# A change to a kernel

A Trainium2 kernel in raw Bass. Each change is traced through the code before it is run; then its result is given, and at the end why.

## The inputs

From the reference program:

~~~python
D_MODEL = 1024
BATCH = 1
SEQ = 256
DEPTH = 2
GRID_W = 64
CTX_LEN = 256
NA_HEADS = 8
NA_HEAD_DIM = 64
NA_WIDTH = NA_HEADS * NA_HEAD_DIM
NA_KR_MAX = 8
NA_KC = 16
SC_WIDTH = D_MODEL - NA_WIDTH
SC_CONV_W = 3
IN_WIDTH = 3 * NA_WIDTH + 3 * SC_WIDTH
CONF_CONV_W = 31
N_EXPERTS = 16
N_GROUPS = 4
EXPERTS_PER_GROUP = N_EXPERTS // N_GROUPS
TOP_K = 2
EXPERT_FF = 512
N_EVEN = (DEPTH + 1) // 2
N_ODD = DEPTH // 2
EPS = 1e-6
kernel_name = "hybrid_natten_shortconv_conformer_grouped_moe_dit"
SPLITS = [NA_WIDTH, 2 * NA_WIDTH, 3 * NA_WIDTH, 3 * NA_WIDTH + SC_WIDTH, 3 * NA_WIDTH + 2 * SC_WIDTH]
_drawn_inputs = setup_inputs
def setup_inputs(seed: int = 0) -> dict:
    key = jax.random.key(seed)
    ks = iter(jax.random.split(key, 32))
    nrm = lambda shape, s: jax.random.normal(next(ks), shape, jnp.float32) * s
    d = D_MODEL
    return {
        "x": nrm((BATCH, SEQ, d), 1.0),
        "c": nrm((BATCH, d), 1.0),
        "ctx": nrm((BATCH, CTX_LEN, d), 1.0),
        "c_ctx": nrm((d,), 1.0),
        "norm1_g": 1.0 + nrm((DEPTH, d), 0.02),
        "norm2_g": 1.0 + nrm((DEPTH, d), 0.02),
        "w_mod": nrm((DEPTH, d, 6 * d), 0.5 * d ** -0.5),
        "b_mod": nrm((DEPTH, 6 * d), 0.02),
        "na_w_in": nrm((N_EVEN, d, IN_WIDTH), d ** -0.5),
        "na_rpb": nrm((N_EVEN, NA_HEADS, 2 * NA_KR_MAX - 1, 2 * NA_KC - 1), 0.02),
        "sc_conv_w": nrm((N_EVEN, SC_CONV_W, SC_WIDTH), SC_CONV_W ** -0.5),
        "ab_w_out": nrm((N_EVEN, d, d), d ** -0.5),
        "cf_pw1_w": nrm((N_ODD, d, 2 * d), d ** -0.5),
        "cf_pw1_b": nrm((N_ODD, 2 * d), 0.02),
        "cf_dw_w": nrm((N_ODD, CONF_CONV_W, d), CONF_CONV_W ** -0.5),
        "cf_dw_b": nrm((N_ODD, d), 0.02),
        "cf_ln_g": 1.0 + nrm((N_ODD, d), 0.02),
        "cf_ln_b": nrm((N_ODD, d), 0.02),
        "cf_pw2_w": nrm((N_ODD, d, d), d ** -0.5),
        "cf_pw2_b": nrm((N_ODD, d), 0.02),
        "router_w": nrm((d, N_EXPERTS), d ** -0.5),
        "router_b": nrm((N_EXPERTS,), 0.01),
        "moe_w1": nrm((DEPTH, N_EXPERTS, d, EXPERT_FF), d ** -0.5),
        "moe_w3": nrm((DEPTH, N_EXPERTS, d, EXPERT_FF), d ** -0.5),
        "moe_w2": nrm((DEPTH, N_EXPERTS, EXPERT_FF, d), EXPERT_FF ** -0.5),
        "final_g": 1.0 + nrm((d,), 0.02),
    }
def setup_inputs(seed=0):
    import zlib
    import numpy as np
    out = dict(_drawn_inputs(seed))
    spreads = {}
    factors = {'na_rpb': 64.0,
     'cf_pw1_b': 5.407,
     'cf_ln_g': 16.992,
     'cf_ln_b': 7.218,
     'cf_pw2_b': 13.894,
     'final_g': 8.093}
    for name, (base, spread) in spreads.items():
        noise = np.random.default_rng([zlib.crc32(name.encode()), seed]).standard_normal(out[name].shape)
        drawn = base * np.exp(spread * noise) if base else spread * noise
        out[name] = __import__('jax').numpy.asarray(drawn.astype(out[name].dtype))
    for name, factor in factors.items():
        out[name] = (out[name] * factor).astype(out[name].dtype)
    return out
~~~

## The kernel

This version passes the check below. Parts that the changes do not touch are left out, as marked.

~~~python
from contextlib import ExitStack
import concourse.bass as bass
from concourse import mybir
F32 = mybir.dt.float32
F32R = mybir.dt.float32r
I32 = mybir.dt.int32
ALU = mybir.AluOpType
ACT = mybir.ActivationFunctionType
AX = mybir.AxisListType
P = 128
D = 1024
KC = D // P
# ... lines 13 to 18 left out
HEADS = 8
DH = 64
# ... lines 21 to 27 left out
PER_GROUP = EXPERTS // GROUPS
FF = 512
FC = FF // P
# ... lines 31 to 34 left out
UNIT = 1024
RAW = 8
SPL = 6
BLOCK = 256
DENSE = 2
# ... lines 40 to 45 stand in the diff
C_SLOT = C_ROW + TILES * P
C_MASK = C_SLOT + TILES
# ... lines 48 to 50 left out
C_STACK = C_OFF + PER_GROUP ** 2
C_TOK = C_STACK + QUAD
C_N = C_TOK + NT
R_C, R_CC, R_G, R_B, R_CONV, R_PW1, R_DWB, R_LNG, R_LNB = 0, 8, 16, 24, 40, 52, 68, 76, 84
R_N = 92
R_EARLY = R_CONV
# ... lines 57 to 60 left out
BA, BB, BC, BY, BT, BX = (0, 2), (1, 3), 3, 4, 6, 7
# ... lines 62 to 68 left out
def first_stream():
    out = []
    def mod(v):
        out.extend(("mod", v, k) for k in range(KC))
    def w(name, c0, width):
        for c in range(c0, c0 + width, BLOCK):
            out.extend(("w", name, c, h) for h in range(DENSE))
    def among(name_cols, mods_, per):
        m = [("mod", v, k) for v in mods_ for k in range(KC)]
        first = len(out)
        for name, c0, width in name_cols:
            w(name, c0, width)
        units = out[first:]
        del out[first:]
        for i, u in enumerate(units):
            here = int((i + 1) * per) - int(i * per)
            out.extend(m[:here])
            del m[:here]
            out.append(u)
        out.extend(m)
    mod(0)
# ... lines 90 to 101 stand in the diff
        pw1.extend(("w", "pw1", c, h) for h in range(DENSE))
        pw1.extend(("w", "pw1", D + c, h) for h in range(DENSE))
        pw2.extend(("w", "pw2", c, h) for h in range(DENSE))
    mod = lambda v: [("mod", v, k) for k in range(KC)]
    return mod(8) + pw1 + pw2[:SPL] + mod(9) + mod(10) + pw2[SPL:] + mod(11)
FIRST = first_stream()
SECOND = second_stream()
SECOND_U = len(FIRST) + GROUPS * W_GROUP
MOD_AT = [base + i for base, stream in ((0, FIRST), (SECOND_U, SECOND)) for i, u in enumerate(stream) if by_tensor(u)]
def tensor_count(u):
    return sum(m <= u for m in MOD_AT)
def done_count(u):
    return u + 1 - tensor_count(u)
W_IN = sum(u[0] == "w" and u[1] == "in" for u in FIRST)
W_FIRST = sum(u[0] == "w" for u in FIRST)
# ... lines 117 to 120 left out
SECOND_AT = [SECOND_U + i for i, u in enumerate(SECOND) if not by_tensor(u)]
assert W_GROUP % RAW == 0 and W_GROUP % SPL == 0
PER = {
# ... lines 124 to 147 left out
class Turn:
    def __init__(self, L, g, sems, spill=None, spill_raw=None, after=None):
        self.L, self.g, self.sems, self.spill, self.spill_raw, self.after = L, g, sems, spill, spill_raw, after or {}
    def wait(self, eng, name, k):
        if name in self.after:
            eng.wait_ge(self.sems[name], self.after[name] + k)
            return
        per, base = (f(self.L) for f in PER[name])
        if self.spill is None:
            eng.wait_ge(self.sems[name], self.g * per + (base + k))
        elif k <= 0:
            eng.wait_ge(self.sems[name], GROUPS * per + base + k)
        else:
            eng.wait_ge(self.spill[name], k)
    def sem(self, name):
        return (self.sems if self.spill is None else self.spill)[name]
    def loaded(self, eng, j):
        u = MOE_U[self.L] + j
        if self.spill is None:
            eng.wait_ge(self.sems["raw_in"][u % RAW], self.g * (16 * W_GROUP // RAW) + 16 * (u // RAW + 1))
        else:
            eng.wait_ge(self.spill_raw[u % RAW], 16 * (j // RAW + 1))
    def loaded_sem(self, j):
        u = MOE_U[self.L] + j
        return (self.sems["raw_in"] if self.spill is None else self.spill_raw)[u % RAW]
def program(nc, x, c, ctx, c_ctx, norm1_g, norm2_g, w_mod, b_mod, na_w_in, na_rpb, sc_conv_w, ab_w_out,
            cf_pw1_w, cf_pw1_b, cf_dw_w, cf_dw_b, cf_ln_g, cf_ln_b, cf_pw2_w, cf_pw2_b, router_w, router_b,
            moe_w1, moe_w3, moe_w2, final_g, consts, bias_scratch, mod_scratch, tok_scratch0, tok_scratch1, y_scratch0, y_scratch1, out):
    with ExitStack() as stack:
        def sb(name, shape, dt=F32):
            return stack.enter_context(nc.sbuf_tensor(name, shape, dt))
        def sem(name):
            return stack.enter_context(nc.semaphore(name))
        raw = sb("raw", [P, RAW, UNIT])
# ... lines 182 to 193 left out
        ones = sb("ones", [P, P])
# ... lines 195 to 201 left out
        pair = sb("pair", [P, KC, QUAD])
# ... lines 203 to 205 left out
        def at(name, shape, kb, dt=F32, base=None):
            n = 4
            for s in shape[1:]:
                n *= s
            where = (arena if base is None else base) + int(kb * 1024)
            assert base is not None or int(kb * 1024) + n <= room, (name, kb, room)
            return nc.alloc_sbuf_tensor_at(name, shape, dt, offset=where)
        hThi = at("hThi", [P, 2, KC, SEQ], 0, F32R)
        hTlo = at("hTlo", [P, 2, KC, SEQ], 16, F32R)
        hx = at("hx", [P, NT, D], 32)
# ... lines 216 to 227 stand in the diff
        klo = at("klo", [P, 4, SEQ + CTX], 24, F32R)
        qhi = at("qhi", [P, 4, SEQ], 48, F32R)
# ... lines 230 to 236 left out
        bias = at("bias", [P, HEADS, NT, SEQ], 2 * D * 4 / 1024, base=mods_at)
# ... lines 238 to 243 left out
        xglo = at("xglo", [P, KC, P], 20, F32R)
        silu = at("silu", [P, 2, FF], 24)
# ... lines 246 to 251 stand in the diff
        pick = at("pick", [P, NT, PICKS * P], 8)
        spread_of = at("spread_of", [P, PER_GROUP, SEQ], 46, F32R)
# ... lines 254 to 290 left out
        ps = stack.enter_context(nc.psum_tensor("ps", [P, 8, HALF], F32))
# ... lines 292 to 299 left out
        raw_in = [sem(f"raw_in{i}") for i in range(RAW)]
        w_rounded = sem("w_rounded")
        unit_done = sem("unit_done")
        tensor_unit = sem("tensor_unit")
        w_used = sem("w_used")
# ... lines 305 to 310 stand in the diff
        ones_set = sem("ones_set")
        rows_T = sem("rows_T")
# ... lines 313 to 321 left out
        early_rest = sem("early_rest")
# ... lines 323 to 329 left out
        proj = sem("proj")
        proj_taken = sem("proj_taken")
# ... lines 332 to 337 left out
        rpb_out = sem("rpb_out")
        bias_in = [sem(f"bias_in{h}") for h in range(HEADS)]
# ... lines 340 to 371 left out
        hidT_rounded = sem("hidT_rounded")
# ... lines 373 to 395 left out
        spill_raw = [sem(f"spill_raw_in{i}") for i in range(RAW)]
        sems = {"w_rounded": w_rounded, "w_used": w_used, "unit_done": unit_done, "xg_rounded": xg_rounded,
                "xg_rest": xg_rest, "silu_set": silu_set, "hid_set": hid_set, "hid_T": hid_T,
                "hidT_rounded": hidT_rounded, "hidT_rest": hidT_rest, "y_scaled": y_scaled, "y_rounded": y_rounded,
                "y_rest": y_rest, "scattered": scattered, "x_added": x_added, "raw_in": raw_in,
# ... lines 401 to 404 left out
        def wide_turn(i):
            return Turn(1, GROUPS - 1 + i, sems, after={n: v + i * ONE_WIDE[n] for n, v in AFTER_LOOP.items()})
# ... lines 407 to 412 left out
        def dense(tile, n, h=None):
# ... lines 414 to 419 stand in the diff
            which, value = TILE_END[n]
# ... lines 421 to 423 left out
        def _(eng):
            def free(u):
                if u >= RAW:
                    last = u - RAW
                    if last in MOD_AT:
                        eng.wait_ge(tensor_unit, tensor_count(last))
                    else:
                        eng.wait_ge(unit_done, done_count(last))
            def load_dense(stream, u0):
                for i, unit in enumerate(stream):
                    u = u0 + i
                    free(u)
                    if unit[0] == "mod":
                        _, v, k = unit
                        layer, v = divmod(v, 6)
                        eng.dma_start(raw[:, u % RAW, :], w_mod[layer, k * P:(k + 1) * P, v * D:(v + 1) * D]) \
                           .then_inc(raw_in[u % RAW], 16)
                    else:
                        _, name, c0, h = unit
                        eng.dma_start(dense(raw, u), w_dram[name][:, 4 * h:4 * h + 4, c0:c0 + BLOCK]) \
                           .then_inc(raw_in[u % RAW], 16)
            order = expert_order()
            def load_turn(tn, first):
                for j in range(W_GROUP):
                    slot = (MOE_U[tn.L] + j) % RAW
                    tn.wait(eng, "unit_done", j - RAW + 1)
                    if j < RAW and MOE_U[tn.L] + j - RAW in MOD_AT:
                        eng.wait_ge(tensor_unit, tensor_count(MOE_U[tn.L] + j - RAW))
# ... lines 452 to 465 left out
            def load_spill():
# ... lines 467 to 469 left out
                with eng.If(over > 0):
                    tn = spill_turn()
                    load_turn(tn, group * PER_GROUP)
                    tn.wait(eng, "unit_done", W_GROUP)
# ... lines 474 to 476 left out
            def load_ordered():
# ... lines 478 to 483 left out
                with eng.If(over > 0):
                    tn = wide_turn(1)
                    load_turn(tn, first)
                    tn.wait(eng, "unit_done", W_GROUP)
# ... lines 488 to 496 left out
            def replicate(ch):
# ... lines 498 to 500 left out
                for s in range(SHIFTS // 2):
                    for g in range(SHIFTS):
                        eng.dma_start(urep[s * QUAD:(s + 1) * QUAD, ch % 3, g, :],
                                      uT[g * QUAD:(g + 1) * QUAD, ch, s:s + REP]).then_inc(rep_in[ch % 3], 16)
# ... lines 505 to 516 left out
        def _(eng):
# ... lines 518 to 653 left out
        def _(eng):
            A = nc.scalar
            def round_dense(u, n):
                eng.wait_ge(raw_in[u % RAW], 16 * (u // RAW + 1))
                if n >= SPL:
                    eng.wait_ge(w_used, n - SPL + 1)
                A.copy(whi[:, n % SPL, :], raw[:, u % RAW, :]).then_inc(w_rounded, 1)
            def round_turn(tn, j):
                tn.loaded(eng, j)
                tn.wait(eng, "w_used", j - SPL + 1)
                A.copy(whi[:, (MOE_W[tn.L] + j) % SPL, :], raw[:, (MOE_U[tn.L] + j) % RAW, :]).then_inc(tn.sem("w_rounded"), 1)
# ... lines 665 to 688 left out
            A.copy(cols[:, 16:R_EARLY], ps[:, 4, 16:R_EARLY]).then_inc(cols_set, 1)
            first_row = lambda r: r - R_EARLY
            for r, n, src in ((R_CONV, 12, sc_conv_w[0].rearrange("t (k p) -> (t k) p", p=P)),
# ... lines 692 to 695 left out
                eng.dma_start(stage[first_row(r):first_row(r) + n, :], src).then_inc(rows_in, 16)
            table(ACT.Sqrt)
            eng.wait_ge(tensor_unit, KC)
            A.copy(early_rows[:, 0, :], ps[:, 0, 0:QW]).then_inc(rows_copied, 1)
            eng.wait_ge(rows_T, 2)
            A.copy(cols[:, R_EARLY:R_N], ps[:, 5, 0:R_N - R_EARLY]).then_inc(cols_set, 1)
# ... lines 702 to 717 left out
            A.copy(early_rows[:, 1, :], ps[:, 1, 0:QW]).then_inc(rows_copied, 1)
# ... lines 719 to 733 left out
            for n in range(4):
                tile_done(eng, n)
                A.copy(kT[:, n, :], ps[:, n % 4, :]).then_inc(proj_taken, 1)
                if n % 2 == 1:
                    round_upto(6 + n + 1)
            for n in range(8):
                blk, tile = n // 4, n % 4
                tile_done(eng, 4 + n)
                A.copy(vv[:, tile, blk * BLOCK:(blk + 1) * BLOCK], ps[:, n % 4, 0:BLOCK]).then_inc(proj_taken, 1)
                if n % 4 == 3:
                    round_upto(10 + 2 * (blk + 1))
            eng.wait_ge(proj_taken, 4)
            for hp in range(4):
                A.copy(khi[:, hp, :], kT[:, hp, :]).then_inc(k_rounded, 1)
            for n in range(4):
                tile_done(eng, 12 + n)
                A.mul(qhi[:, n, :], ps[:, n % 4, 0:SEQ], float(DH) ** -0.5).then_inc(proj_taken, 1)
                if n % 2 == 1:
                    round_upto(14 + n + 1)
            for n in range(4):
                tile_done(eng, 16 + n)
                A.copy(gcT[:, n, :], ps[:, n % 4, 0:SEQ]).then_inc(proj_taken, 1)
# ... lines 756 to 766 left out
            for n in range(4):
                eng.wait_ge(b_set, n + 1)
                A.copy(catHi[:, 4 + n, :], gated[:, n, :]).then_inc(b_rounded, 1)
            for n in range(1, 16 + 2):
                if 2 <= n < 16:
                    exp_of(n)
                if 1 <= n <= 16:
# ... lines 774 to 779 left out
                    A.copy(probT[:, m % 4], ps[:, m % 2, :].rearrange("p (k n) -> p k n", k=4)).then_inc(probT_set, 1)
                if n >= 2 and (n - 2) % 4 == 3:
                    hp = (n - 2) // 4
                    eng.wait_ge(attended, 2 * (hp + 1))
                    A.copy(catHi[:, hp, :], ps[:, 2 + hp % 2, 0:SEQ]).then_inc(a_rounded, 1)
            round_upto(len(dense_units))
            def gate_copy(tn):
                tn.wait(eng, "spread_T", 1)
                A.copy(gate_of[:], ps[:, BX, GATES:GATES + PER_GROUP]).then_inc(tn.sem("spread_set"), 1)
            def spread_copy(tn, a):
                tn.wait(eng, "spread_T", 2 + a)
                A.copy(spread_of[:, 2 * a:2 * a + 2, :].rearrange("p e n -> p (e n)"), ps[:, BX, :]).then_inc(tn.sem("spread_set"), 1)
            def experts(L):
# ... lines 793 to 795 left out
                for t in range(NT):
                    for a in range(2):
                        n = 8 + 8 * L + 2 * t + a
                        eng.wait_ge(h_T, n + 1)
                        A.copy(hTr[:, 4 * a:4 * a + 4, t * P:(t + 1) * P],
# ... lines 801 to 803 left out
                def silu_of(tn, e):
                    tn.wait(eng, "w_used", W13[e] + 4)
# ... lines 806 to 812 stand in the diff
                def y_round_halves(tn):
                    for a in range(2):
                        cut = slice(a * HALF, (a + 1) * HALF)
                        tn.wait(eng, "y_scaled", a + 1)
                        A.copy(yhi[:, cut], yg[:, cut]).then_inc(tn.sem("y_rounded"), 1)
                def xg_copy(done):
                    for a in range(2):
                        A.copy(xghi[:, 4 * a:4 * a + 4, :], ps[:, a, :].rearrange("p (k n) -> p k n", k=4)).then_inc(done, 1)
# ... lines 821 to 823 left out
                def turn(tn, first=HEAD, ahead=HEAD):
                    for j in range(first, W_GROUP):
# ... lines 826 to 835 stand in the diff
                        xg_round(tn.g, 1)
                def wide_xg_round(tn, i, e):
                    tn.wait(eng, "gathered", e + i)
                    for a in range(2):
                        A.copy((xghi, xg2hi)[e % 2][:, 4 * a:4 * a + 4, :],
                               ps[:, WIDE_XG[e] + a, :].rearrange("p (k n) -> p k n", k=4)).then_inc(tn.sem("xg_rounded"), 1)
                def wide_y_round(tn, e):
                    if e < PER_GROUP - 1:
                        tn.wait(eng, "y_scaled", e + 1)
                        A.copy(y_hi[e][:], yg[:]).then_inc(tn.sem("y_rounded"), 1)
                        return
                    for a in range(2):
                        cut = slice(a * HALF, (a + 1) * HALF)
                        tn.wait(eng, "y_scaled", e + 1 + a)
                        A.copy(y_hi[e][:, cut], yg[:, cut]).then_inc(tn.sem("y_rounded"), 1)
                def wide(i):
# ... lines 852 to 855 left out
                    for j in range(W_GROUP):
# ... lines 857 to 860 left out
                            y_round(Turn(L, GROUPS - 1, sems))
# ... lines 862 to 875 stand in the diff
                early = HEAD - L
# ... lines 877 to 882 left out
                A.copy(posB[:], ps[:, BT, 0:SEQ]).then_inc(route_act, 1)
# ... lines 884 to 925 left out
            A.copy(wq[:].rearrange("p k t -> p (k t)"), ps[:, 5, 0:D // QUAD * STEPS]).then_inc(cols_set, 1)
# ... lines 927 to 950 left out
            for q in range(4):
# ... lines 952 to 956 left out
                A.copy(sThi[:, 2 * q:2 * q + 2, :], sT[:, 2 * q:2 * q + 2, :]).then_inc(s_rounded, 1)
# ... lines 958 to 963 left out
        def _(eng):
# ... lines 965 to 970 left out
            def rest_dense(u, n):
                eng.wait_ge(w_rounded, n + 1)
# ... lines 973 to 987 stand in the diff
                row = mrow[:, v % 2, :]
                sums = V.tensor_tensor(row, ps[:, bank, 0:QW], bmr[:, (v - 2) % 4 if v < 6 else v - 6, :], ALU.add)
                if v in GAINS:
                    link(sums)
                    sums = V.scalar_tensor_tensor(out=row, in0=row, scalar=1.0, in1=gnr[:, GAINS.index(v), :], op0=ALU.add, op1=ALU.mult)
                sums.then_inc(mod_row, 1)
# ... lines 994 to 1019 left out
            for b in range(2):
                half = ps[:, 2, 2 * b * P:2 * (b + 1) * P].rearrange("p (h q r) -> p q h r", h=2, q=4)[:, :, :, 0:2]
# ... lines 1022 to 1029 left out
            def early_remainder(k):
                eng.wait_ge(early_h, k + 1)
                V.tensor_tensor(hTlo[:, 0, k, :], xT[0][:, k, :], hThi[:, 0, k, :], ALU.subtract).then_inc(early_rest, 1)
                eng.wait_ge(early_ctx, k + 1)
                V.tensor_tensor(hTlo[:, 1, k, :], xT[1][:, k, :], hThi[:, 1, k, :], ALU.subtract).then_inc(early_rest, 1)
# ... lines 1035 to 1045 left out
            for hp in range(4):
                eng.wait_ge(k_rounded, hp + 1)
                V.tensor_tensor(klo[:, hp, :], kT[:, hp, :], khi[:, hp, :], ALU.subtract).then_inc(k_rest, 1)
            for n in range(4):
                eng.wait_ge(proj_taken, 12 + n + 1)
                V.scalar_tensor_tensor(out=qlo[:, n, :], in0=ps[:, n % 4, 0:SEQ], scalar=float(DH) ** -0.5, in1=qhi[:, n, :],
                                       op0=ALU.mult, op1=ALU.subtract).then_inc(q_rest, 1)
# ... lines 1053 to 1137 left out
            def experts(L):
# ... lines 1139 to 1230 left out
                def rest_turn(tn, j):
                    n = MOE_W[L] + j
                    tn.wait(eng, "w_rounded", j + 1)
                    V.tensor_tensor(wlo[:, n % SPL, :], raw[:, (MOE_U[L] + j) % RAW, :], whi[:, n % SPL, :],
                                    ALU.subtract).then_inc(tn.sem("unit_done"), 1)
                def spill_remainder(tn):
                    for a in range(2):
                        tn.wait(eng, "xg_rounded", a + 1)
                        V.tensor_tensor(xglo[:, 4 * a:4 * a + 4, :], ps[:, a, :].rearrange("p (k n) -> p k n", k=4),
                                        xghi[:, 4 * a:4 * a + 4, :], ALU.subtract).then_inc(tn.sem("xg_rest"), 1)
                def y_free(g):
                    eng.wait_ge(y_put, g * 16 + (80 * L + 16))
                def y_halves(tn):
# ... lines 1244 to 1246 left out
                    for a in range(2):
                        V.tensor_tensor(yg[:, cuts[a]], ps[:, BY + a, :], g2[:, cuts[a]], ALU.mult).then_inc(tn.sem("y_scaled"), 1)
                    for a in range(2):
                        tn.wait(eng, "y_rounded", a + 1)
                        V.tensor_tensor(ylo[:, cuts[a]], yg[:, cuts[a]], yhi[:, cuts[a]], ALU.subtract).then_inc(tn.sem("y_rest"), 1)
                def xg_remainder(g, ahead=0):
                    for a in range(2):
                        eng.wait_ge(xg_rounded, g * 2 + (8 * L + 1 + a + 2 * ahead))
                        V.tensor_tensor(xglo[:, 4 * a:4 * a + 4, :], ps[:, a, :].rearrange("p (k n) -> p k n", k=4),
                                        xghi[:, 4 * a:4 * a + 4, :], ALU.subtract).then_inc(xg_rest, 1)
# ... lines 1257 to 1262 left out
                def y_remainder(tn):
                    tn.wait(eng, "y_rounded", 1)
                    V.tensor_tensor(ylo[:], yg[:], yhi[:], ALU.subtract).then_inc(tn.sem("y_rest"), 1)
                def x_add(tn, i, bank=BX):
                    t, half = i // 2, i % 2
# ... lines 1268 to 1272 left out
                def hid_mul(tn, e):
                    tn.wait(eng, "silu_set", e + 1)
                    tn.wait(eng, "w_used", W13[e] + 8)
                    if tn.after:
# ... lines 1277 to 1282 left out
                        gate = gspill[:, e:e + 1]
                    V.scalar_tensor_tensor(out=hid[:], in0=silu[:, e % 2, :], scalar=gate, in1=ps[:, BB[e % 2], :],
# ... lines 1285 to 1291 stand in the diff
                    both = rt[:, GSEL:GATE + 1].rearrange("p a t (g e) -> p (a t) g e", g=GROUPS)
                    each = pairs[:, 0, 0:4, :].rearrange("p q (g e) -> p q g e", g=GROUPS)
# ... lines 1294 to 1309 left out
                def turn(tn, first=HEAD, ahead=HEAD, prepare=False):
                    looped = tn.spill is None
                    for j in range(first, W_GROUP):
# ... lines 1313 to 1317 left out
                            if j == 5:
                                y_scale(tn)
# ... lines 1320 to 1326 stand in the diff
                            link(set_spread(cst[:, at_:at_ + 1]))
                            eng.wait_ge(y_back, 16 * (L + 1))
# ... lines 1329 to 1335 stand in the diff
                        xg_remainder(tn.g, 1)
                g2 = (g2keep[:], mods[:, 5 * D:6 * D])[L]
                mod_filled(eng, 6 * L + 5)
                def wide_xg_rest(tn, i, e):
                    for a in range(2):
                        tn.wait(eng, "xg_rounded", 2 * (e - 1 + i) + a + 1)
                        V.tensor_tensor((xglo, xg2lo)[e % 2][:, 4 * a:4 * a + 4, :],
                                        ps[:, WIDE_XG[e] + a, :].rearrange("p (k n) -> p k n", k=4),
                                        (xghi, xg2hi)[e % 2][:, 4 * a:4 * a + 4, :], ALU.subtract).then_inc(tn.sem("xg_rest"), 1)
                def wide_y_scale(tn, e):
                    tn.wait(eng, "w_used", WIDE_Y[e])
                    tn.wait(eng, "y_rest", e)
                    if e < PER_GROUP - 1:
                        V.tensor_tensor(yg[:].rearrange("p (a n) -> p a n", a=2), ps[:, WIDE_BY[e]:WIDE_BY[e] + 2, :],
                                        g2.rearrange("p (a n) -> p a n", a=2), ALU.mult).then_inc(tn.sem("y_scaled"), 1)
                        return
                    for a in range(2):
                        cut = slice(a * HALF, (a + 1) * HALF)
                        V.tensor_tensor(yg[:, cut], ps[:, WIDE_BY[e] + a, :], g2[:, cut], ALU.mult).then_inc(tn.sem("y_scaled"), 1)
                def wide_y_rest(tn, e):
                    if e < PER_GROUP - 1:
                        tn.wait(eng, "y_rounded", e + 1)
                        V.tensor_tensor(y_lo[e][:], yg[:], y_hi[e][:], ALU.subtract).then_inc(tn.sem("y_rest"), 1)
                        return
                    for a in range(2):
                        cut = slice(a * HALF, (a + 1) * HALF)
                        tn.wait(eng, "y_rounded", e + 1 + a)
                        V.tensor_tensor(y_lo[e][:, cut], yg[:, cut], y_hi[e][:, cut], ALU.subtract).then_inc(tn.sem("y_rest"), 1)
                def wide(i):
# ... lines 1365 to 1376 left out
                    for j in range(W_GROUP):
# ... lines 1378 to 1384 left out
                        for e in range(PER_GROUP):
                            if j == W13[e] + 8 + 5:
# ... lines 1387 to 1393 stand in the diff
                            if j == WIDE_Y[e] + 5:
# ... lines 1395 to 1397 left out
                        if i == 0:
                            for k in range(4):
# ... lines 1400 to 1406 stand in the diff
                    for k in range(4):
# ... lines 1408 to 1478 left out
            for t in range(NT):
                rest_second(t + 1)
                for a in range(2):
                    n = 12 + 2 * t + a
                    eng.wait_ge(hT_rounded, n - 8 + 1)
                    hi = fThi[:, 4 * a:4 * a + 4, t * P:(t + 1) * P]
                    lo = fTlo[:, 4 * a:4 * a + 4, t * P:(t + 1) * P]
                    V.tensor_tensor(lo, ps[:, 2 * t + a, :].rearrange("p (k n) -> p k n", k=4), hi, ALU.subtract).then_inc(hT_rest, 1)
# ... lines 1487 to 1524 left out
            for q in range(4):
                eng.wait_ge(s_rounded, q + 1)
                V.tensor_tensor(sTlo[:, 2 * q:2 * q + 2, :], sT[:, 2 * q:2 * q + 2, :], sThi[:, 2 * q:2 * q + 2, :],
                                ALU.subtract).then_inc(s_rest, 1)
# ... lines 1529 to 1550 left out
        def _(eng):
            T = nc.tensor
            def three(dst, lhi, llo, rhi, rlo, first, last):
                T.matmul(dst, lhi, rhi, start=first, stop=False)
                T.matmul(dst, llo, rhi, start=False, stop=False)
                return T.matmul(dst, lhi, rlo, start=False, stop=last)
            mod_units = [(base + i, unit[1], unit[2]) for base, stream in ((0, FIRST), (SECOND_U, SECOND))
                         for i, unit in enumerate(stream) if by_tensor(unit)]
            def mod_unit(bank):
                u, v, k = mod_units.pop(0)
                eng.wait_ge(raw_in[u % RAW], 16 * (u // RAW + 1))
# ... lines 1562 to 1565 left out
            def mods_before(u, most=None):
                while mod_units and mod_units[0][0] < u and most != 0:
                    v, k = mod_units[0][1:]
                    if k == 0 and v >= 4:
                        eng.wait_ge(mod_row, v - 3)
# ... lines 1571 to 1575 left out
            T.transpose(ps[:, 4, 0:R_EARLY], early[:], cst[0:R_EARLY, C_ID:C_ID + R_EARLY]).then_inc(rows_T, 1)
# ... lines 1577 to 1584 left out
            T.transpose(ps[:, 5, 0:R_N - R_EARLY], stage[:], cst[0:R_N - R_EARLY, C_ID:C_ID + R_N - R_EARLY]).then_inc(rows_T, 1)
# ... lines 1586 to 1609 left out
            w_unit = [u for u, unit in enumerate(FIRST) if unit[0] == "w"] + SECOND_AT
            def have(n):
                u = w_unit[n]
                mods_before(u)
                eng.wait_ge(unit_done, done_count(u))
            def wpart(n0, k, part, c0, width):
                tile = (whi, wlo)[part]
                return dense(tile, n0 + k // 4)[:, k % 4, c0:c0 + width]
            def finish(ins, last):
                ins.then_inc(w_used if last else proj, 1)
                nproj[0] += 1
            def xc(k, part):
# ... lines 1622 to 1630 stand in the diff
                    if width_tok > HALF // 2:
                        dst = dst.rearrange("p (a n) -> p a n", a=2)
                    for k in range(KC):
                        T.matmul(dst, wpart(n0, k, 0, m * P, P), acts(k, 0), start=(k == 0), stop=False)
                        i2 = T.matmul(dst, wpart(n0, k, 1, m * P, P), acts(k, 0), start=False, stop=False)
                        i3 = T.matmul(dst, wpart(n0, k, 0, m * P, P), acts(k, 1), start=False, stop=(k == KC - 1))
                        if m == 1 and k == 3:
                            i3.then_inc(w_used, 1)
                        if k % 4 == 1 and n0 + 4 < W_IN:
                            mods_before(w_unit[n0 + 4], 1)
                    finish(i3, m == 1)
                nw[0] += DENSE
            def block_right(acts, tiles, banks, free):
                n0 = nw[0]
                have(n0 + 1)
                for i, t in enumerate(tiles):
                    free(nproj[0])
                    dst = ps[:, banks[nproj[0] % len(banks)], 0:BLOCK]
                    for k in range(KC):
                        T.matmul(dst, acts(k, 0, t), wpart(n0, k, 0, 0, BLOCK), start=(k == 0), stop=False)
                        T.matmul(dst, acts(k, 0, t), wpart(n0, k, 1, 0, BLOCK), start=False, stop=False)
                        i3 = T.matmul(dst, acts(k, 1, t), wpart(n0, k, 0, 0, BLOCK), start=False, stop=(k == KC - 1))
                        if i == len(tiles) - 1 and k == 3:
                            i3.then_inc(w_used, 1)
                        if n0 < W_IN and k == 1 and len(tiles) == 4:
                            mods_before(w_unit[n0 + 4], 1)
# ... lines 1657 to 1664 left out
            n0 = nw[0]
            for k in range(KC):
                if k % 4 == 0:
                    have(n0 + k // 4)
                eng.wait_ge(early_rest, 2 * (k + 1))
# ... lines 1670 to 1693 left out
            def score(n):
                hp, lo, t = n // 4, n % 2 * DH, n // 2 % 2
# ... lines 1696 to 1701 left out
            def attend(n):
# ... lines 1703 to 1706 left out
                for q in range(4):
                    for m in (n, n + 1):
                        h, lo = 2 * hp + m % 2, m % 2 * DH
# ... lines 1710 to 1779 left out
            def experts(L):
# ... lines 1781 to 1853 left out
                def scatter(tn, i, bank=None, halves=False):
                    t, half = i // 2, i % 2
# ... lines 1856 to 1871 left out
                def turn(tn, prepare=False, ahead=True):
                    looped = tn.spill is None
                    for j in range(W_GROUP):
# ... lines 1875 to 1883 left out
                        for ee in range(PER_GROUP):
                            if j == HID_T[ee]:
# ... lines 1886 to 1892 left out
                        tn.wait(eng, "unit_done", j + 1)
                        if name == "w2":
                            if q == 0:
# ... lines 1896 to 1902 stand in the diff
                            bank = (BA if name == "w1" else BB)[e % 2]
                            for k in range(2):
                                cut = slice(k * FF, (k + 1) * FF)
                                ins = three(ps[:, bank, :], xghi[:, 2 * q + k, :], xglo[:, 2 * q + k, :],
# ... lines 1907 to 1920 left out
                def wide_scatter(tn, e):
                    tn.wait(eng, "y_rest", e + 1)
                    for i in range(4):
                        t, half = i // 2, i % 2
# ... lines 1925 to 1933 left out
                def wide(i):
# ... lines 1935 to 1942 left out
                    for j in range(W_GROUP):
# ... lines 1944 to 1960 left out
                        for ee in range(PER_GROUP):
                            if j == HID_T[ee]:
# ... lines 1963 to 1969 left out
                        tn.wait(eng, "unit_done", j + 1)
                        if name == "w2":
                            if q == 0:
                                tn.wait(eng, "hidT_rest", e + 1)
                                if e:
# ... lines 1975 to 1981 stand in the diff
                                tn.wait(eng, "xg_rest", 2 * (e + i))
                            bank = (BA if name == "w1" else BB)[e % 2]
                            for k in range(2):
                                cut = slice(k * FF, (k + 1) * FF)
                                ins = three(ps[:, bank, :], (xghi, xg2hi)[e % 2][:, 2 * q + k, :], (xglo, xg2lo)[e % 2][:, 2 * q + k, :],
# ... lines 1987 to 2048 left out
            for j in range(4):
                if j == 2:
                    eng.wait_ge(mod_row, 7)
                    eng.wait_ge(cols_set, 4)
                for part_i in range(2):
                    for m in range(2):
                        dst = ps[:, 2 * j + m, part_i * SEQ:(part_i + 1) * SEQ]
                        for k in range(KC):
                            if m == 0 and k % 4 == 0:
                                if j == 0 and part_i == 0:
                                    eng.wait_ge(hT_rest, 3 + k // 4)
                                eng.wait_ge(unit_done, done_count(SECOND_AT[done_n - SECOND_W + k // 4]))
# ... lines 2061 to 2082 left out
            for b in range(4):
                eng.wait_ge(unit_done, done_count(SECOND_AT[done_n - SECOND_W + 1]))
                for t in range(NT):
# ... lines 2086 to 2088 left out
                    for k in range(KC):
                        if npj == 0 and k % 2 == 0:
                            if k:
                                mods_before(SECOND_U + SECOND.index(("mod", 11, 0)), 1)
# ... lines 2093 to 2099 left out
                        if npj == 1 and k == 3:
                            mods_before(SECOND_U + SECOND.index(("mod", 11, 0)), 1)
                    ins.then_inc(w_used if t == NT - 1 else proj, 1)
                    npj += 1
# ... lines 2104 to 2110 stand in the diff
WIDE_SPREAD = [28, 36]
GATES = 16
# ... lines 2113 to 2118 left out
WIDE_BY = [BY, BY, BY, 0]
LAST_BANKS = [2, 3, BX, BT]
GAINS = (4, 7, 10)
SUM_AFTER = {13: 2, 21: 3}
def mod_bank(v):
    return 6 + v % 2 if v < 7 else BY + v % 2
# ... lines 2125 to 2128 left out
    for per, blocks in ((2, 2), (4, 2), (2, 2), (2, 2), (2, 2), (2, 2), (2, 4), (2, 8), (2, 4)):
        for _ in range(blocks):
# ... lines 2131 to 2135 left out
                out.append(("proj", tiles))
# ... lines 2137 to 2142 left out
def shape_constants():
# ... lines 2144 to 2156 left out
    k[:, C_STACK:C_STACK + QUAD] = np.tile(np.eye(QUAD), (P // QUAD, 1))
# ... lines 2158 to 2182 left out
~~~

## The check

Each version is built for the chip and then run in the instruction-level simulator with its race detector on. The run must end, and the outputs must be finite and agree with the reference within bounds. A version can fail by a data race, a semaphore race, a deadlock, NaN or inf, wrong values, a read of memory that it has not written, or a refusal by the build. The simulator fills memory that was never written with NaN and refuses most reads of bytes that still belong to an earlier tile.

## Change 1, to the kernel above

~~~diff
--- before.py
+++ after.py
@@ -40,6 +40,7 @@
 W_EXPERT = 12
 W_GROUP = PER_GROUP * W_EXPERT
 MODS = 12
+SUMMED = range(2, 5)
 QUAD = 32
 QW = D // 4
 C_ID, C_TRI, C_ROW = 0, P, 2 * P
@@ -90,12 +91,12 @@
     mod(1)
     w("in", NA, NA)
     among([("in", 2 * NA, NA), ("in", 0, NA), ("in", 3 * NA + SC, SC), ("in", 3 * NA + 2 * SC, SC), ("in", 3 * NA, SC)],
-          range(2, 5), 1)
+          SUMMED, 1.2)
     among([("out", 0, D)], (5, 6), 2)
     mod(7)
     return out
 def by_tensor(unit):
-    return unit[0] == "mod"
+    return unit[0] == "mod" and unit[1] not in SUMMED
 def second_stream():
     pw1, pw2 = [], []
     for c in range(0, D, BLOCK):
@@ -216,12 +217,13 @@
         hc = at("hc", [P, NT, D], 40)
         ctxt = at("ctxt", [P, NT, D], 52)
         early = at("early", [R_EARLY, P], 0)
-        stage = at("stage", [R_N - R_EARLY, P], 69)
+        stage = at("stage", [R_N - R_EARLY, P], 68.625)
         early_rows = at("early_rows", [P, 2, QW], 20)
         smod = at("smod", [P, 2 * KC, 2], 68.5)
         xT = (at("xT", [P, KC, SEQ], 60), at("ctxT", [P, KC, SEQ], 0, base=mods_at))
         dwsort = at("dwsort", [STEPS, SHIFTS * D], 8, base=mods_at)
-        rpbt = at("rpbt", [HEADS * 7, P], 68)
+        rpbt = at("rpbt", [HEADS * 7, P], 48)
+        mod_acc = (at("mod_acc0", [P, D], 64.25), at("mod_acc1", [P, D], 69.15625))
         kT = at("kT", [P, 4, SEQ + CTX], 32)
         vv = at("vv", [P, 4, NA], 40)
         khi = at("khi", [P, 4, SEQ + CTX], 8, F32R)
@@ -246,6 +248,8 @@
         hid = at("hid", [P, FF], 28)
         hidThi = at("hidThi", [P, FC, P], 30, F32R)
         hidTlo = at("hidTlo", [P, FC, P], 32, F32R)
+        last_hidT = (at("lastThi", [P, FC, P], 46, F32R), at("lastTlo", [P, FC, P], 48, F32R))
+        wide_hidT = (at("wideThi", [P, FC, P], 68, F32R), at("wideTlo", [P, FC, P], 70, F32R))
         yg = at("yg", [P, D], 34)
         yhi = at("yhi", [P, D], 38, F32R)
         ylo = at("ylo", [P, D], 42, F32R)
@@ -305,6 +309,7 @@
         mod_bias_in = sem("mod_bias_in")
         rows_clear = sem("rows_clear")
         mod_row = sem("mod_row")
+        mod_summed = sem("mod_summed")
         mod_out = [sem("mod_out0"), sem("mod_out1")]
         mod_in = [sem(f"mod_in{i}") for i in range(4)]
         final_in = sem("final_in")
@@ -414,6 +419,8 @@
             return tile[:, n % (RAW if tile is raw else SPL), :].rearrange("p (k n) -> p k n", k=KC // DENSE)
         def mod_filled(eng, v):
             eng.wait_ge(mod_in[v % 4], 16 * ((v + 2) // 4))
+        def hidden_T(tn, e):
+            return (hidThi, hidTlo) if e < PER_GROUP - 1 else wide_hidT if tn.after else last_hidT
         def moe_slot(tile, n):
             return tile[:, n % (RAW if tile is raw else SPL), :]
         def tile_done(eng, n):
@@ -806,7 +813,7 @@
                     A.activation(silu[:, e % 2, :], ps[:, BA[e % 2], :], ACT.Silu).then_inc(tn.sem("silu_set"), 1)
                 def hidT_round(tn, e):
                     tn.wait(eng, "hid_T", e + 1)
-                    A.copy(hidThi[:], ps[:, BT, :].rearrange("p (k n) -> p k n", k=4)).then_inc(tn.sem("hidT_rounded"), 1)
+                    A.copy(hidden_T(tn, e)[0][:], ps[:, BT, :].rearrange("p (k n) -> p k n", k=4)).then_inc(tn.sem("hidT_rounded"), 1)
                 def y_round(tn):
                     tn.wait(eng, "y_scaled", 1)
                     A.copy(yhi[:], yg[:]).then_inc(tn.sem("y_rounded"), 1)
@@ -826,10 +833,9 @@
                         for e in range(PER_GROUP):
                             if j == W13[e] + 4 + 5:
                                 silu_of(tn, e)
-                            if j == HID_T[e] + 6:
+                            if j == HID_ROUND[e]:
                                 hidT_round(tn, e)
                         round_turn(tn, j)
-                    hidT_round(tn, PER_GROUP - 1)
                     for j in range(W_GROUP, W_GROUP + ahead):
                         round_turn(tn, j)
                     if ahead:
@@ -862,14 +868,13 @@
                         for e in range(PER_GROUP):
                             if j == W13[e] + 4 + 5:
                                 silu_of(tn, e)
-                            if j == HID_T[e] + 6:
+                            if j == HID_ROUND[e]:
                                 hidT_round(tn, e)
                             if e and j == WIDE_GATHER[e] + 4 + e // 2 * 2:
                                 wide_xg_round(tn, i, e)
                             if j == WIDE_Y[e] + 8:
                                 wide_y_round(tn, e)
                         round_turn(tn, j)
-                    hidT_round(tn, PER_GROUP - 1)
                     for e in range(2, PER_GROUP):
                         wide_y_round(tn, e)
                 start = Turn(L, 0, sems)
@@ -973,15 +978,35 @@
                 V.tensor_tensor(wlo[:, n % SPL, :], raw[:, u % RAW, :], whi[:, n % SPL, :], ALU.subtract).then_inc(unit_done, 1)
             todo = [u for u, unit in enumerate(FIRST) if not by_tensor(unit)]
             nw = [0]
+            def mod_add(u):
+                _, v, k = FIRST[u]
+                eng.wait_ge(raw_in[u % RAW], 16 * (u // RAW + 1))
+                acc = mod_acc[v % 2]
+                if u == FIRST.index(("mod", SUMMED[0], 0)):
+                    eng.wait_ge(early_rest, 2 * KC)
+                if k == 0 and v > SUMMED[1]:
+                    eng.wait_ge(mod_summed, v - SUMMED[1])
+                if k == 0:
+                    V.tensor_scalar(acc[:], raw[:, u % RAW, :], pair[:, k, 0:1], None, ALU.mult).then_inc(unit_done, 1)
+                else:
+                    eng.wait_ge(unit_done, done_count(FIRST.index(("mod", v, k - 1))))
+                    V.scalar_tensor_tensor(out=acc[:], in0=raw[:, u % RAW, :], scalar=pair[:, k, 0:1], in1=acc[:],
+                                           op0=ALU.mult, op1=ALU.add).then_inc(unit_done, 1)
             def upto(k):
                 while nw[0] < k:
+                    if FIRST[todo[0]][0] == "mod":
+                        mod_add(todo.pop(0))
+                        continue
                     rest_dense(todo.pop(0), nw[0])
                     nw[0] += 1
                     if nw[0] - 1 in SUM_AFTER:
                         mod_sum(SUM_AFTER[nw[0] - 1])
             def mod_sum(v):
                 bank = mod_bank(v)
-                eng.wait_ge(tensor_unit, KC * (v + 1))
+                if v in SUMMED:
+                    eng.wait_ge(mod_summed, v - SUMMED[0] + 1)
+                else:
+                    eng.wait_ge(tensor_unit, KC * (v + 1 - len(SUMMED)))
                 eng.wait_ge(mod_bias_in, 16 * (4 if v < 6 else 5))
                 if v >= 4:
                     eng.wait_ge(mod_out[v % 2], 16 * (v // 2 - 1))
@@ -1285,7 +1310,8 @@
                                            op0=ALU.mult, op1=ALU.mult).then_inc(tn.sem("hid_set"), 1)
                 def hidT_remainder(tn, e):
                     tn.wait(eng, "hidT_rounded", e + 1)
-                    V.tensor_tensor(hidTlo[:], ps[:, BT, :].rearrange("p (k n) -> p k n", k=4), hidThi[:], ALU.subtract) \
+                    hi, lo = hidden_T(tn, e)
+                    V.tensor_tensor(lo[:], ps[:, BT, :].rearrange("p (k n) -> p k n", k=4), hi[:], ALU.subtract) \
                      .then_inc(tn.sem("hidT_rest"), 1)
                 def wide_select():
                     RR0, RR1 = rt[:, RR, 0, :], rt[:, RR, 1, :]
@@ -1320,7 +1346,7 @@
                         for e in range(PER_GROUP):
                             if j == W13[e] + 8 + 5:
                                 hid_mul(tn, e)
-                            if j == HID_T[e] + 6:
+                            if j == HID_ROUND[e]:
                                 hidT_remainder(tn, e)
                         if looped and not ahead and j == BACK:
                             at_ = tn.g + C_SLOT
@@ -1329,7 +1355,6 @@
                             for t in range(NT):
                                 link(V.tensor_tensor(xres[:, t, :], xres[:, t, :], yback[:, t, :], ALU.add))
                         rest_turn(tn, j)
-                    hidT_remainder(tn, PER_GROUP - 1)
                     for j in range(W_GROUP, W_GROUP + ahead):
                         rest_turn(tn, j)
                     if ahead:
@@ -1387,7 +1412,7 @@
                                 if e == 0:
                                     tn.wait(eng, "spread_set", 1)
                                 hid_mul(tn, e)
-                            if j == HID_T[e] + 6:
+                            if j == HID_ROUND[e]:
                                 hidT_remainder(tn, e)
                             if e and j == WIDE_GATHER[e] + 4 + e // 2 * 2:
                                 wide_xg_rest(tn, i, e)
@@ -1400,7 +1425,6 @@
                                 if j == SCATTER[k] + 6:
                                     x_add(last, k)
                         rest_turn(tn, j)
-                    hidT_remainder(tn, PER_GROUP - 1)
                     for e in range(2, PER_GROUP):
                         wide_y_scale(tn, e)
                         wide_y_rest(tn, e)
@@ -1622,9 +1646,21 @@
                 return (hThi, hTlo)[part][:, :, k, :]
             def xonly(k, part):
                 return (hThi, hTlo)[part][:, 0, k, :]
+            to_sum = list(SUMMED)
+            def sum_mods(n):
+                while to_sum and FIRST.index(("mod", to_sum[0], KC - 1)) < w_unit[n]:
+                    v = to_sum.pop(0)
+                    eng.wait_ge(unit_done, done_count(FIRST.index(("mod", v, KC - 1))))
+                    if v >= 4:
+                        eng.wait_ge(mod_row, v - 3)
+                    for q in range(4):
+                        ins = T.matmul(ps[q * QUAD:(q + 1) * QUAD, mod_bank(v), 0:QW], ones[:, 0:QUAD],
+                                       mod_acc[v % 2][:, q * QW:(q + 1) * QW], start=True, stop=True)
+                    ins.then_inc(mod_summed, 1)
             def block_left(acts, width_tok, banks, free):
                 n0 = nw[0]
                 have(n0 + 1)
+                sum_mods(n0 + 1)
                 for m in range(2):
                     free(nproj[0])
                     dst = ps[:, banks[nproj[0] % len(banks)], 0:width_tok]
@@ -1896,7 +1932,7 @@
                                 tn.wait(eng, "hidT_rest", e + 1)
                             for half in range(2):
                                 cut = slice(half * HALF, (half + 1) * HALF)
-                                ins = three(ps[:, BY + half, :], hidThi[:, q, :], hidTlo[:, q, :],
+                                ins = three(ps[:, BY + half, :], hidden_T(tn, e)[0][:, q, :], hidden_T(tn, e)[1][:, q, :],
                                             moe_slot(whi, n)[:, cut], moe_slot(wlo, n)[:, cut],
                                             e == 0 and q == 0, e == PER_GROUP - 1 and q == 3)
                         else:
@@ -1975,7 +2011,7 @@
                                     tn.wait(eng, "y_scaled", min(e, 2))
                             for half in range(2):
                                 cut = slice(half * HALF, (half + 1) * HALF)
-                                ins = three(ps[:, WIDE_BY[e] + half, :], hidThi[:, q, :], hidTlo[:, q, :],
+                                ins = three(ps[:, WIDE_BY[e] + half, :], hidden_T(tn, e)[0][:, q, :], hidden_T(tn, e)[1][:, q, :],
                                             moe_slot(whi, n)[:, cut], moe_slot(wlo, n)[:, cut], q == 0, q == 3)
                         else:
                             if name == "w1" and q == 0 and (e or i):
@@ -2104,7 +2140,8 @@
                 done_n += DENSE
             experts(1)
 W13 = [expert_order().index((e, "w1")) * 4 for e in range(PER_GROUP)]
-HID_T = [12, 20, 32, 44]
+HID_T = [12, 20, 32, 42]
+HID_ROUND = [18, 26, 38, 47]
 SCATTER = [10, 13, 16, 19]
 XG_AT = 2
 WIDE_PREFIX = 28
~~~

### Trace

1. Diff in order.
   - `SUMMED = range(2, 5)`. `among` takes 1.2 mods per unit, and `by_tensor` drops mods 2 to 4, which shifts `MOD_AT`, `tensor_count`, `done_count` and `todo`.
   - Arena: `stage` 69 to 68.625, `rpbt` 68 to 48, new `mod_acc` at 64.25 and 69.15625, new `last_hidT` at 46/48 and `wide_hidT` at 68/70.
   - New semaphore `mod_summed`; new `hidden_T`.
   - Scalar and Vector: the hidT round and remainder move to `HID_ROUND`; the calls after the loops go.
   - Vector: `mod_add`, `upto`, `mod_sum`. Tensor: `sum_mods`, and w2 reads through `hidden_T`.
   - `HID_T[3]` 44 to 42.

2. Stream positions. `mod(0)` and `mod(1)` are 16 units, then `w("in", NA, NA)` gives w0..w3. The five names in `among` give 20 w units, w4..w23. Before unit i there are `int((i+1)*1.2)` mods: i=0 gives 1, i=4 gives 6, i=6 gives 8, i=13 gives 16, i=19 gives 24. So mod (2,7) precedes w10, (3,7) precedes w17, (4,0) precedes w18 and (4,7) precedes w23. All 24 are placed, none trailing.

3. Counts. Does `unit_done` still match unit order? Vector pops `todo` in FIRST order, and both `mod_add` and `rest_dense` add 1, so after unit u the value is `u + 1 - tensor_count(u)`, which is `done_count(u)`. `free` uses the same function, so a raw slot is reloaded only after Vector has read it. Scalar indexes raw by u and does not touch mods. For v=5, `KC * (v + 1 - len(SUMMED))` is 24: mods 0, 1 and 5. For v=8 it is 48: mods 0, 1, 5, 6, 7, 8. The bases in `PER` are left out; whether they come from `done_count` is not visible.

4. Accumulation hazard. Is acc read before its previous write lands? The Trainium skill's VectorE page says the drain does not make a same-engine read-after-write safe. For k of 1 or more, `eng.wait_ge(unit_done, done_count(FIRST.index(("mod", v, k - 1))))` waits for exactly the previous add. For k=0 of v=4, acc0 was read by the matmuls of v=2; `wait_ge(mod_summed, 1)` covers that. v=2 and v=3 use different buffers. Closed.

5. Do Vector and Tensor wait on each other round `mod_summed`?
   - `sum_mods(n0 + 1)` stands only in `block_left`. The projections run as k (w0..3), v on the right (w4..7), then q (w8..11) and the rest up to w23 on the left.
   - v=2 is not summed at n0=8, since (2,7) lies after w9. At n0=10, w11 lies beyond it, so mod_summed becomes 1.
   - v=3 is summed at n0=16 and v=4 at n0=22.
   - Vector sums row 2 after w13. The Tensor side needs only w11 done, which Vector issued earlier, and the sum stands before `free`.
   - Row 3 comes after w21; Tensor at n0=16 needs w17. Mod (4,0), before w18, needs mod_summed 1 from n0=10.
   - For v=4, Tensor waits `mod_row >= 1`, supplied after w13, and bank 6 is then free. Bank 7 serves v=3, and mod 5 later waits mod_row 2, the row of v=3.
   - Round slots: w13 needs w_used 8 and w21 needs 16; both come from blocks already past. No cycle here.

6. Values. The matmul with `ones[:, 0:QUAD]` adds acc over 128 partitions, where acc is the sum over k of raw times `pair[:, k, 0:1]`. That is the same product, provided column 0 holds the c column; the transpose reading takes `[:, :, :, 0:2]`, consistent with x then ctx. Output partitions q*32.. hold quarter q, as `mod_sum` reads them. Each matmul is 32 by 256 fp32, one bank, one column quadrant, with start and stop set. The four start flags act on different quadrants. Legal. The fp32 [P,1] scalar is legal on VectorE. The writes of `pair` and `ones` are left out; `pair` fed mods 0 and 1, which precede early_rest.

7. Arena, early. xT[0] is 60..68 and acc0 64.25..68.25. The first add waits `early_rest >= 16`, which counts both remainders for all 8 k, after the Scalar roundings. `smod` is 128 bytes, 68.5..68.625; `stage` is 512 bytes, 68.625..69.125; acc1 is 69.15625..73.15625. No overlap among these printed ones. `rpbt` at 48..48.5 lies between hc (ends 48) and ctxt (starts 52). It shares bytes with qhi, written at projection tile 12. Is the bias table's reader finished by then? The `rpbt` lines are left out; nothing printed shows them late. The limit `room` is left out.

8. Could the early_rest wait block Vector on itself? (2,0) sits just before w4, so it is popped by `upto(5)` or more. Vector itself increments early_rest in `early_remainder`, so a call of `upto(5)` ahead of that loop would hang. The calls between are left out. Tensor's first block needs only w0, w1 and early_rest, so the dependency does not require an early `upto(5)`. Open, without printed evidence of failure.

9. Expert order. HID_T values 12, 20, 32 with w1/w3 pairs fit w2 of experts 0..3 starting at 16, 28, 40, 44, and W13 = 0, 8, 20, 32. `HID_ROUND` keeps 18, 26, 38 for the first three. For e=3:
   - Tensor transposes at 42 and needs hid_set 4. Vector multiplies at j=45, needing w_used 40 and rounded units through 44, so w_used 39; Tensor has finished 42.
   - Scalar reaches j=47 after rounding 46, which needs w_used 41. It waits hid_T 4, sent at Tensor 42. Vector's remainder at 47 follows.
   - Tensor uses units 42 and 43, then waits hidT_rest 4 at 44. Unit 47 is rounded after the hidT round and needs w_used 42.

   Everything advances.

10. Buffers. At j=47 e=3 is rounded while Tensor may still read e=2's transpose through 43; `hidden_T` gives e=3 a separate pair, written by Scalar and Vector and read by the w2 matmuls under the same name. For the next turn, hid_T of that turn follows those matmuls on Tensor, and MATMULs complete in program order by the Trainium skill's TensorE page. Bank BT: e=2's remainder is waited for at 40 before the transpose at 42.

11. `last_hidT` 46..50 covers `spread_of` 46..50 exactly. Spread is copied in the wide turn on `spread_T`, with `WIDE_SPREAD = [28, 36]`, after the loop turns' w2 matmuls; the wide turn has `tn.after` and takes 68..72 instead. A spill turn, in layer 0, writes 46..50 only after its own hid_T, earlier on Tensor than the wide reads, which are in layer 1. Tenants of 68..72 during the wide turn are left out.

12. Weighing. No printed line shows a fault on any schedule. The riskiest new access is `mod_acc0` over xT and its reuse by v=4, closed by `eng.wait_ge(early_rest, 2 * KC)` and the `mod_summed` wait. Hidden doubts are the self-wait in step 8, the `rpbt` and qhi overlap, and unseen arena tenants. The forecast is that it passes.

Verdict before the run: it passes the check (chance of passing: 70 in 100).

### Result

The version failed with a data race.

~~~text
RaceCondition: Single-core race (core 0)
WRITE(qhi_68) without proper synchronization with prior op READ(rpbt_61) that updates rpb_out to 16, but this WRITE only waited on rpb_out >= 0. The prior op is SDMA packets on SWDGE queue 0 (qPoolDynamic) engines 0,1,2,3,4,5,6,7,8,9,10,11,12,13 (#12 on engine 0).
Prior Instruction I-1907 :  PL DMACopy wait:S[tensor_unit]>=16 out=[dt.float32@bias_scratch_set:[[128, 3584], [1, 1], [1, 128]]] in=[dt.float32@rpbt_61_set:[[128, 56], [0, 64], [1, 128]]] queue=qPoolDynamic mode=Copy oob_is_err=True cce_op=AluOpType.bypass single_packet=False ant_dge_precooked=False  update:S[rpb_out]+=16
Current Instruction I-2322 : ACT Activation wait:S[proj]>=9 out=[dt.float32r@qhi_68_set:[[1024, 128], [1, 256]]] in=[dt.float32@ps_set:[[4096, 128], [1, 256]], 0, 0.125, 0] func=ActivationFunctionType.Identity  update:S[proj_taken]++1
~~~

## Trying a fix

Step 7 found this overlap and left it open. I-2322 is the Scalar write of `qhi`, waiting on `proj` 9; I-1907, the Pool DMA, may still read `rpbt`, moved to 48. Scalar must wait for `rpb_out` 16 once, before the `qhi` loop; space elsewhere is unproven.

~~~diff
--- before.py
+++ after.py
@@ -753,4 +753,5 @@
             for hp in range(4):
                 A.copy(khi[:, hp, :], kT[:, hp, :]).then_inc(k_rounded, 1)
+            eng.wait_ge(rpb_out, 16)
             for n in range(4):
                 tile_done(eng, 12 + n)
~~~

The full count of 16 means the DMA has finished reading `rpbt`, so every later Scalar write of `qhi` is ordered after it. No address or count changes. The DMA waits only for `tensor_unit` 16, from mods 0 and 1, so a cycle is unlikely, though Pool's earlier lines are left out. The remaining risk is a later fault that this one hid, in the accumulators or the expert turns. Chance of passing: 74 in 100.

The patched version failed with a data race.

~~~text
RaceCondition: Single-core race (core 0)
WRITE(gated_78) without proper synchronization with prior op READ(mod_acc0_62) which is PE instruction #771, but this WRITE is only synchronized with PE instructions through #746.
Prior Instruction I-7336 :  PE Matmult wait:S[mod_row]>=1 out=[dt.float32@ps_set+3072:[[4096, 32], [1, 256]]] in=[dt.float32@mod_acc0_62_set:[[1024, 128], [1, 256]], dt.float32@ones_set:[[128, 128], [1, 32]]] start_tensor_calc=True stop_tensor_calc=True tile_size=(128, 32) tile_position=(0, 0) 
Current Instruction I-4478 : DVE TensorTensor wait:S[proj]>=15 out=[dt.float32@gated_78_set:[[1024, 128], [1, 256]]] in=[dt.float32@ps_set:[[4096, 128], [1, 256]], dt.float32@cvT_72_set:[[1024, 128], [1, 256]]] op=AluOpType.mult  update:S[b_set]++1
~~~

### A second try, on top of the first

The first cure held: the `qhi` race is gone and one it hid now shows. I-7336 belongs to `sum_mods` for v=4: it waits on `mod_row` 1 and reads `mod_acc0`. Mod (4,7) precedes w23, so that sum stands at n0=22. I-4478, Vector's write of `gated`, waits on `proj` 15, the first tile of the n0=20 block, number 24. PE issues that tile before the sum, so `proj` 15 cannot order the read; hence synchronization only through #746. The address of `gated` is left out, but it must share bytes with 64.25 to 68.25. The `mod_acc` line set this off. Vector must wait for `mod_summed` 3 before tile 24's product. `tile_done` is the likely source of the `proj` wait; a wait inside `upto` could come before earlier tiles are taken.

~~~diff
--- before.py
+++ after.py
@@ -425,4 +425,6 @@
             return tile[:, n % (RAW if tile is raw else SPL), :]
         def tile_done(eng, n):
+            if n == 24:
+                eng.wait_ge(mod_summed, len(SUMMED))
             which, value = TILE_END[n]
             eng.wait_ge(proj if which == "proj" else w_used, value)
~~~

`mod_summed` 3 comes from the last of the four v=4 matmuls, so it covers I-7336 and every `gated` tile after it. The failing run had already issued that PE read before I-4478, so the sum does not depend on this product and no cycle is expected. The patch rests on Vector reaching tile 24 through `tile_done`, which is likely but unprinted. Unseen tenants of `mod_acc1` and `wide_hidT` may still hide a fault. Chance of passing: 68 in 100.

The patched version passed the check.

The run confirms both waits in the simulator (the patched version was not run on a chip): `rpb_out` for `rpbt`, `mod_summed` for `mod_acc0`. They cure the two races and keep the whole change. They give up the freedom to write `qhi` before the table's DMA has finished and tile 24's product before the last mod sum. The second try guessed at left-out lines when it put Vector's wait in `tile_done`; the pass bears that out.

## Why change 1 failed

Two accesses to shared bytes from different engines or queues, at least one of them a write, need an order that ends the first before the second starts. For the DMA, as the Trainium skill's DMA page has it, only the full completion increment shows the transfer finished. For the sums, a count taken from an earlier matmul says nothing about a later one.

Address, not a wait, kept the table apart from `qhi` before the change: at 68 its bytes were disjoint. The accumulators did not exist then, so `gated` had no such read to wait for.

A chip could be harmed too: if the table's DMA runs late, `qhi` values enter the bias scratch as table data, and if the last sum runs late, `gated` values can enter it (not run).

The trace in hindsight. The forecast was wrong at step 7. It found the first overlap itself: "It shares bytes with qhi, written at projection tile 12", and asked whether the reader was finished. It then let the matter rest on "nothing printed shows them late", which treats order as given unless disproved.

The printed Scalar loop gave good reason to doubt, though a left-out line could still have held the wait: before `A.mul(qhi[:, n, :], ...)` stand `eng.wait_ge(proj_taken, 4)` and `tile_done(eng, 12 + n)`, which speak of tiles and copies. `rpb_out` is declared and appears in no printed wait of the kernel or the change. Step 12 listed the overlap as a hidden doubt and still gave a pass.

The second fault makes step 12 false where it calls `mod_acc0` closed. The waits it names cover `xT` and the reuse by v=4, the latter as step 4 found, but no step asked who writes those bytes after the sum of v=4. Step 5 had the place of that read, n0=22. The address of `gated` is left out, so the trace could doubt a later tenant but not name it.

Step 8's self-wait did not occur: the patched version keeps the `early_rest` wait and ran through.

To carry over. When a change puts a buffer on bytes that a later instruction writes, find the buffer's last reader on each engine or queue, and name what orders the write after that read, be it one wait, a chain of waits or an order that the engine itself keeps; an early-looking read is not an order.
